# Start-up of the first layer: the first input tile is handled in two halves, and the first value matmuls are reordered by operand

A Trainium2 kernel in raw Bass, reviewed for correctness before it was run.

## The reference

~~~python
import jax, jax.numpy as jnp
from jax import lax
import numpy as np
D_MODEL = 1024
BATCH = 1
SEQ = 512
DEPTH = 2
DIL_GROUPS = ((128, 1), (512, 4), (2048, 16))
N_GROUPS = 3
A_HEADS = 8
A_HEAD_DIM = 64
A_WIDTH = N_GROUPS * A_HEADS * A_HEAD_DIM
A_OUT = A_HEADS * A_HEAD_DIM
ROT_DIM = A_HEAD_DIM // 4
ROPE_THETA = 500000.0
ATT_BLOCK = 128
NEG_INF = -1e30
R_HEADS = 4
R_KEY_DIM = 128
R_VAL_DIM = 256
R_QK = R_HEADS * R_KEY_DIM
R_V = R_HEADS * R_VAL_DIM
R_CHUNK = 128
R_ROT_BASE = 10000.0
D_FF = 4 * D_MODEL
NORM_EPS = 1e-6
_SIZES = (A_WIDTH, A_WIDTH, A_WIDTH, R_QK, R_QK, R_V, R_V, D_MODEL, D_MODEL)
D_IN = sum(_SIZES)
SPLIT_POINTS = tuple(sum(_SIZES[:i + 1]) for i in range(len(_SIZES) - 1))
kernel_name = "dilated_attn_retention_gated_hybrid"
def rmsnorm(x, g):
    xf = x.astype(jnp.float32)
    y = xf * lax.rsqrt(jnp.mean(xf * xf, axis=-1, keepdims=True) + NORM_EPS)
    return (y * g.astype(jnp.float32)).astype(x.dtype)
def rotary(x, pos, rot_dim, base):
    half = rot_dim // 2
    inv = 1.0 / (base ** (jnp.arange(half, dtype=jnp.float32) / half))
    ang = pos.astype(jnp.float32)[:, None] * inv[None, :]
    cos = jnp.cos(ang)[None, :, None, :]
    sin = jnp.sin(ang)[None, :, None, :]
    xr = x[..., :rot_dim].astype(jnp.float32)
    x1, x2 = xr[..., :half], xr[..., half:]
    rot = jnp.concatenate([x1 * cos - x2 * sin, x1 * sin + x2 * cos], axis=-1).astype(x.dtype)
    return jnp.concatenate([rot, x[..., rot_dim:]], axis=-1)
def dilated_group_attention(q, k, v, window, dilation):
    b, s, h, dh = q.shape
    span = dilation * ATT_BLOCK
    L = -(-s // span) * span
    n_sub = L // dilation
    nb = n_sub // ATT_BLOCK
    reach = window // dilation
    def to_blocks(t):
        t = jnp.pad(t, ((0, 0), (0, L - s), (0, 0), (0, 0)))
        t = t.reshape(b, n_sub, dilation, h, dh).transpose(0, 2, 3, 1, 4)
        return t.reshape(b, dilation, h, nb, ATT_BLOCK, dh)
    def with_prev(t):
        prev = jnp.pad(t, ((0, 0), (0, 0), (0, 0), (1, 0), (0, 0), (0, 0)))[:, :, :, :-1]
        return jnp.concatenate([prev, t], axis=-2)
    qb, kb, vb = to_blocks(q), to_blocks(k), to_blocks(v)
    kk, vv = with_prev(kb), with_prev(vb)
    scores = jnp.einsum('brhnqd,brhnkd->brhnqk', qb, kk).astype(jnp.float32) * (dh ** -0.5)
    qi = jnp.arange(ATT_BLOCK)[:, None]
    kj = jnp.arange(2 * ATT_BLOCK)[None, :]
    dist = qi + ATT_BLOCK - kj
    band = (dist >= 0) & (dist <= reach)
    blk = jnp.arange(nb)[:, None, None]
    mask = band[None] & ((blk > 0) | (kj >= ATT_BLOCK)[None])
    scores = jnp.where(mask, scores, NEG_INF)
    m = jnp.max(scores, axis=-1, keepdims=True)
    p = jnp.exp(scores - m)
    den = jnp.sum(p, axis=-1, keepdims=True)
    out = jnp.einsum('brhnqk,brhnkd->brhnqd', (p / den).astype(v.dtype), vv)
    lse = (m + jnp.log(den))[..., 0]
    def from_blocks(t):
        rest = t.shape[5:]
        t = t.reshape((b, dilation, h, n_sub) + rest)
        t = jnp.moveaxis(t, 3, 1)
        return t.reshape((b, L, h) + rest)[:, :s]
    return from_blocks(out), from_blocks(lse)
def retention(q, k, v):
    b, s, h, dk = q.shape
    dv = v.shape[-1]
    nc = s // R_CHUNK
    C = R_CHUNK
    lg = jnp.log1p(-(2.0 ** (-5.0 - jnp.arange(h, dtype=jnp.float32))))
    def chunks(t, d):
        return t.astype(jnp.float32).reshape(b, nc, C, h, d).transpose(0, 3, 1, 2, 4)
    qc = chunks(q, dk)
    kc = chunks(k, dk) * (dk ** -0.5)
    vc = chunks(v, dv)
    idx = jnp.arange(C, dtype=jnp.float32)
    diff = idx[:, None] - idx[None, :]
    decay = jnp.where(diff >= 0, jnp.exp(diff[None] * lg[:, None, None]), 0.0)
    zeta = jnp.exp((C - 1 - idx)[None, :] * lg[:, None])
    xi = jnp.exp((idx + 1)[None, :] * lg[:, None])
    chunk_decay = jnp.exp(C * lg)[None, :, None, None]
    inner_s = jnp.einsum('bhncd,bhnmd->bhncm', qc, kc) * decay[None, :, None]
    inner = jnp.einsum('bhncm,bhnme->bhnce', inner_s, vc)
    kv = jnp.einsum('bhncd,bhnce->bhnde', kc * zeta[None, :, None, :, None], vc)
    def step(state, kv_i):
        return state * chunk_decay + kv_i, state
    _, prev_states = lax.scan(step, jnp.zeros((b, h, dk, dv), jnp.float32), jnp.moveaxis(kv, 2, 0))
    prev_states = jnp.moveaxis(prev_states, 0, 2)
    cross = jnp.einsum('bhncd,bhnde->bhnce', qc * xi[None, :, None, :, None], prev_states)
    out = inner + cross
    return out.transpose(0, 2, 3, 1, 4).reshape(b, s, h, dv)
def hybrid_layer(x, g_mix, w_in, w_a, w_b, w_o, g_ffn, w_up, w_down):
    b, s, _ = x.shape
    pos = jnp.arange(s)
    hn = rmsnorm(x, g_mix)
    proj = hn @ w_in
    qa, ka, va, qr, kr, vr, gr, ga, gb = jnp.split(proj, SPLIT_POINTS, axis=-1)
    def heads_a(t):
        return t.reshape(b, s, N_GROUPS * A_HEADS, A_HEAD_DIM)
    qa = rotary(heads_a(qa), pos, ROT_DIM, ROPE_THETA).reshape(b, s, N_GROUPS, A_HEADS, A_HEAD_DIM)
    ka = rotary(heads_a(ka), pos, ROT_DIM, ROPE_THETA).reshape(b, s, N_GROUPS, A_HEADS, A_HEAD_DIM)
    va = va.reshape(b, s, N_GROUPS, A_HEADS, A_HEAD_DIM)
    outs, lses = [], []
    for gi, (window, dilation) in enumerate(DIL_GROUPS):
        o, l = dilated_group_attention(qa[:, :, gi], ka[:, :, gi], va[:, :, gi], window, dilation)
        outs.append(o.astype(jnp.float32))
        lses.append(l)
    wts = jax.nn.softmax(jnp.stack(lses, axis=0), axis=0)
    y_a = jnp.sum(wts[..., None] * jnp.stack(outs, axis=0), axis=0).astype(x.dtype)
    y_a = y_a.reshape(b, s, A_OUT) @ w_a
    qr = rotary(qr.reshape(b, s, R_HEADS, R_KEY_DIM), pos, R_KEY_DIM, R_ROT_BASE)
    kr = rotary(kr.reshape(b, s, R_HEADS, R_KEY_DIM), pos, R_KEY_DIM, R_ROT_BASE)
    ret = retention(qr, kr, vr.reshape(b, s, R_HEADS, R_VAL_DIM))
    ret = ret * lax.rsqrt(jnp.mean(ret * ret, axis=-1, keepdims=True) + NORM_EPS)
    y_b = (jax.nn.silu(gr.astype(jnp.float32)) * ret.reshape(b, s, R_V)).astype(x.dtype) @ w_b
    merged = jax.nn.sigmoid(ga) * y_a + jax.nn.sigmoid(gb) * y_b
    x = x + merged @ w_o
    h2 = rmsnorm(x, g_ffn)
    x = x + jnp.square(jax.nn.relu(h2 @ w_up)) @ w_down
    return x
def setup_inputs(seed: int = 0) -> dict:
    key = jax.random.key(seed)
    ks = jax.random.split(key, 10)
    f32 = jnp.float32
    def w(k, shape, fan_in):
        return jax.random.normal(k, shape, f32) * (fan_in ** -0.5)
    def gain(k, shape):
        return 1.0 + 0.05 * jax.random.normal(k, shape, f32)
    return {
        "x": jax.random.normal(ks[0], (BATCH, SEQ, D_MODEL), f32),
        "mix_norm": gain(ks[1], (DEPTH, D_MODEL)),
        "w_in": w(ks[2], (DEPTH, D_MODEL, D_IN), D_MODEL),
        "w_a": w(ks[3], (DEPTH, A_OUT, D_MODEL), A_OUT),
        "w_b": w(ks[4], (DEPTH, R_V, D_MODEL), R_V),
        "w_o": w(ks[5], (DEPTH, D_MODEL, D_MODEL), D_MODEL),
        "ffn_norm": gain(ks[6], (DEPTH, D_MODEL)),
        "w_up": w(ks[7], (DEPTH, D_MODEL, D_FF), D_MODEL),
        "w_down": w(ks[8], (DEPTH, D_FF, D_MODEL), D_FF),
        "final_norm": gain(ks[9], (D_MODEL,)),
    }
def reference(x, mix_norm, w_in, w_a, w_b, w_o, ffn_norm, w_up, w_down, final_norm):
    for layer in range(DEPTH):
        x = hybrid_layer(x, mix_norm[layer], w_in[layer], w_a[layer], w_b[layer], w_o[layer],
                         ffn_norm[layer], w_up[layer], w_down[layer])
    return rmsnorm(x, final_norm)
_drawn_inputs = setup_inputs
def setup_inputs(seed=0):
    import zlib
    import numpy as np
    out = dict(_drawn_inputs(seed))
    spreads = {}
    factors = {}
    for name, (base, spread) in spreads.items():
        noise = np.random.default_rng([zlib.crc32(name.encode()), seed]).standard_normal(out[name].shape)
        drawn = base * np.exp(spread * noise) if base else spread * noise
        out[name] = __import__('jax').numpy.asarray(drawn.astype(out[name].dtype))
    for name, factor in factors.items():
        out[name] = (out[name] * factor).astype(out[name].dtype)
    return out
~~~

## The kernel before

This version passed the check below.

Parts that the change does not touch are left out, as marked.

~~~python
from contextlib import ExitStack
import concourse.bass as bass
from concourse import mybir
P = 128
F32 = mybir.dt.float32
F32R = mybir.dt.float32r
BF16 = mybir.dt.bfloat16
ALU = mybir.AluOpType
ACT = mybir.ActivationFunctionType
EPS = 1e-6
HALVES = (slice(0, 1024), slice(1024, 2048))
SHUFFLE = [(i + 8 if i < 8 else i - 8) if i < 16 else i for i in range(32)]
UNIT_CREDIT = 4
MM_CREDIT = 4
BANK_CREDIT = 1
WARM = 14
def trunk(nc, a):
    S = a["x"].shape[1]
    D = a["x"].shape[2]
    DEPTH = a["w_in"].shape[0]
    KT = D // P
    TB = S // P
    FF = a["w_up"].shape[2]
    GROUPS, PAIRS = 3, 4
    DH = 64
    A_W = GROUPS * PAIRS * P
    HEADS = 2 * PAIRS
    RH, RV = 4, 256
    AW = PAIRS * P
    KA = AW // P
    CH = FF // D
    COL_QR = 3 * A_W
    COL_VR = COL_QR + 2 * RH * P
    COL_GR = COL_VR + RH * RV
    COL_GA = COL_GR + RH * RV
    COL_GB = COL_GA + D
    V_U, P_U, G_U, O_U, M_U = 2, 6, 4, 2, 8
# ... lines 38 to 42 left out
    LU = M0 + CH * M_U
    LQ = LU - P0
    with ExitStack() as ctx:
        def sb(name, shape, dt):
            return ctx.enter_context(nc.sbuf_tensor(name, shape, dt))
        def ps(name, cols):
            return ctx.enter_context(nc.psum_tensor(name, [P, cols], F32))
        def sem(name):
            return ctx.enter_context(nc.semaphore(name))
# ... lines 52 to 147 left out
        yo = ps("yo", S)
        rb = ps("rb", S)
        sigR = [qkR[:, 0, :], prob[:, 0, :]]
        sqR = [qkR[:, 1, :], prob[:, 1, :]]
        root = prob[:, 1, :]
        xbank = [sc[:, 0:S], sc[:, S:2 * S], pt[:, 0:S], pt[:, S:2 * S]]
        tbank = [yo[:], rb[:], pj[0][:], pj[1][:]]
        fbank = [xbank[0:2], xbank[2:4], [yo[:], pj[0][:]], [pj[1][:], rb[:]]]
        vbanks = [xbank, [yo[:], pj[0][:], pj[1][:], rb[:]], xbank]
        gains_in = sem("gains_in")
        mask_in = sem("mask_in")
        ident_in = sem("ident_in")
        tables_in = sem("tables_in")
        tables_done = sem("tables_done")
        const_set = sem("const_set")
        X_PIECES = ((0, 1), (1, 2), (2, 4), (4, 6), (6, 8))
        x_in = [sem(f"x_in{i}") for i in range(len(X_PIECES))]
        first_in = [sem(f"first_in{i}") for i in range(2)]
        first_hi = sem("first_hi")
        first_lo = sem("first_lo")
        x_spilled = sem("x_spilled")
        x_back = sem("x_back")
        x_turned = sem("x_turned")
        x_init = sem("x_init")
        gain_set = sem("gain_set")
        pairs_open = sem("pairs_open")
        landed = [sem(f"landed{i}") for i in range(2)]
        hi_done = sem("hi_done")
        lo_done = sem("lo_done")
        mm_done = sem("mm_done")
        bank_free = [sem(f"bank_free{i}") for i in range(2)]
        sq_done = sem("sq_done")
        sum_done = sem("sum_done")
        mean_done = sem("mean_done")
        std_done = sem("std_done")
        rstd_done = sem("rstd_done")
        diag_done = sem("diag_done")
# ... lines 185 to 256 left out
        ST_ORDER = (0, 1, 2, 3)
        ST_BANK = (0, 0, 0, S - P)
# ... lines 259 to 265 left out
        w_in_t = a["w_in"].rearrange("l (k p) (t c) -> l p k t c", p=P, c=P)
        w_in_next = a["w_in"][:, :, P:].rearrange("l (k p) (t c) -> l p k t c", p=P, c=P)
        w_in_u = a["w_in"].rearrange("l (k p) (t c) -> l p k t c", p=P, c=2 * P)
        w_in_v = a["w_in"].rearrange("l (k p) (t c) -> l p k t c", p=P, c=4 * P)
        w_a_u = a["w_a"].rearrange("l (k p) (t c) -> l p k t c", p=P, c=2 * P)
        w_b_u = a["w_b"].rearrange("l (k p) (t c) -> l p k t c", p=P, c=2 * P)
        w_o_u = a["w_o"].rearrange("l (k p) (t c) -> l p k t c", p=P, c=2 * P)
        w_up_u = a["w_up"].rearrange("l (k p) (t c) -> l p k t c", p=P, c=2 * P)
        w_down_u = a["w_down"].rearrange("l (f k p) (t c) -> l p f k t c", p=P, k=KT, c=2 * P)
        rstd_scratch = nc.dram_tensor("rstd_scratch", [S, 1], F32, kind="Internal").ap()
        scratch = nc.dram_tensor("stats_scratch", [S, 2 * 2], F32, kind="Internal").ap()
        x_scratch = nc.dram_tensor("x_scratch", [P, KT, S], F32, kind="Internal").ap()
        row_scratch = nc.dram_tensor("row_scratch", [2 * 2, S], F32, kind="Internal").ap()
        @block.sync
        def _(sp):
            def x_piece(i):
                c = slice(X_PIECES[i][0] * P, X_PIECES[i][1] * P)
                sp.dma_start(x_nat[:, :, c], a["x"].rearrange("b (t p) d -> p (b t) d", p=P)[:, :, c]).then_inc(x_in[i], 16)
            x_piece(0)
            def load(n, halves, opens=None):
                for i, (dst, src) in enumerate(halves):
                    sp.wait_ge(lo_done, (n - 1) * 2 + i + 1 + UNIT_CREDIT)
                    if opens and i == 0:
                        sp.sem_inc(opens, 1)
                    sp.dma_start(dst, src).then_inc(landed[i], 16)
            def pair(v, *ts):
                d = raw[:].rearrange("p (o k c) -> p o k c", o=2, c=P)
                return [(d[:, o], v[:, :, t, :]) for o, t in enumerate(ts)]
            def cols(v, t):
                d = raw[:].rearrange("p (k c) -> p k c", k=KT)
                return [(d[:, m:m + 4, :], v[:, m:m + 4, t, :]) for m in (0, 4)]
            def half_unit(n, v, t):
                d = raw[:].rearrange("p (k c) -> p k c", k=KT)
                sp.wait_ge(lo_done, (n - 1) * 2 + 1 + UNIT_CREDIT)
                sp.dma_start(d[:, 0:KA, :], v[:, 0:KA, t, :]).then_inc(landed[0], 16)
                sp.wait_ge(lo_done, (n - 1) * 2 + 2 + UNIT_CREDIT)
                sp.sem_inc(landed[1], 16)
            for l in range(0, DEPTH):
                def value_weights(g):
                    for u in range(V_U):
                        d = raw[:].rearrange("p (k c) -> p k c", k=4)
                        n = l * LU + V0 + g * V_U + u
                        for i in range(2):
                            sp.wait_ge(lo_done, (n - 1) * 2 + i + 1 + UNIT_CREDIT)
                            k = 4 * u + 2 * i
                            if n == 0 and i == 0:
                                for kk in range(2):
                                    sp.dma_start(d[:, kk:kk + 1, :],
                                                 w_in_v[l, :, kk:kk + 1, 2 * GROUPS + g, :]).then_inc(first_in[kk], 16)
                                    x_piece(1 + kk)
                                sp.sem_inc(landed[0], 16)
# ... lines 317 to 328 left out
                def x_out():
                    sp.wait_ge(h_ready, (2 * l + 1) * KT)
                    sp.dma_start(x_scratch, x[:]).then_inc(x_spilled, 16)
                def x_again():
# ... lines 333 to 342 left out
                def first_four(n, v, i):
                    loads = [(n + g, v[l], PAIRS * g + i, PAIRS * (GROUPS + g) + i) for g in range(GROUPS)]
                    return loads + [(n + 3, v[l], COL_QR // P + i, COL_QR // P + RH + i)]
                def load_pair(n, v, t0, t1, opens=None):
                    load(n, pair(v, t0, t1), opens)
                def last_two(i):
# ... lines 349 to 370 left out
                for i in range(0, PAIRS - 1):
                    J = l * PAIRS + i
# ... lines 373 to 380 left out
                last_two(PAIRS - 1)
                def gates(p, exchanges=None):
                    n = l * LU + G0 + p * G_U
                    load(n + 0, cols(w_in_u[l], COL_GA // 256 + p))
# ... lines 385 to 413 left out
        def _(act):
            nc.scalar.dma_start(ident[:], a["ident"]).then_inc(ident_in, 16)
            nc.scalar.dma_start(gains[:], a["gains"]).then_inc(gains_in, 16)
            act.wait_ge(const_set, 4)
            nc.scalar.copy(warm[:], eps[:])
            def hi_halves(n, s):
                for i, c in enumerate(HALVES):
                    act.wait_ge(landed[i], n * 16 + 16)
                    nc.scalar.copy(w_hi[s][:, c], raw[:, c]).then_inc(hi_done, 1)
            def ahead(l, base, per, i, u):
                n = l * LU + base + i * per + u + 1
# ... lines 425 to 430 left out
            def square(J, k):
                if k >= 2:
                    act.wait_ge(sum_done, J * (KT - 1) + max(k - 2, 1))
                nc.scalar.activation(sq[:, k % 2, :], x[:, k, :], ACT.Square).then_inc(sq_done, 1)
            def split(J, k):
                act.wait_ge(hn_done, J * KT + k + 1)
                nc.scalar.copy(h_hi[:, k, :], hn[:, k % 2, :]).then_inc(h_hi_done, 1)
            def by_residues(l, k):
                act.wait_ge(h_ready, l * 2 * KT + k + 1)
                nc.scalar.copy(res_hi[:, k, :].rearrange("p (r m) -> p r m", r=4), by_residue(h_hi[:, k, :]))
                nc.scalar.copy(res_lo[:, k, :].rearrange("p (r m) -> p r m", r=4),
                               by_residue(h_lo[:, k, :])).then_inc(res_done, 1)
            def rms(i):
                act.wait_ge(mean_done, i + 1)
                nc.scalar.activation(std[:], rb[:, 0:TB], ACT.Sqrt, bias=eps[:]).then_inc(std_done, 1)
            def x_copy(k):
                act.wait_ge(x_turned, k + 1)
                nc.scalar.copy(x[:, k, :], tbank[k % 4]).then_inc(x_init, 1)
            def x_square(k):
                act.wait_ge(x_init, k + 1)
                square(0, k)
            def hi_half(n, i):
                act.wait_ge(landed[i], n * 16 + 16)
                nc.scalar.copy(w_hi[n % 2][:, HALVES[i]], raw[:, HALVES[i]]).then_inc(hi_done, 1)
            x_copy(0)
            act.wait_ge(first_in[0], 16)
            nc.scalar.copy(w_hi[0][:, 0:512], raw[:, 0:512]).then_inc(first_hi, 1)
            split(0, 0)
            x_copy(1)
            act.wait_ge(first_in[1], 16)
            nc.scalar.copy(w_hi[0][:, 512:1024], raw[:, 512:1024]).then_inc(hi_done, 1)
            split(0, 1)
            x_square(0)
            nc.scalar.dma_start(mask[:], a["mask"]).then_inc(mask_in, 16)
            x_copy(2)
            hi_half(0, 1)
            for k in range(2, KT):
                split(0, k)
                x_square(k - 1)
                if k + 1 < KT:
                    x_copy(k + 1)
                if k == 3:
                    hi_half(1, 0)
                if k == 5:
                    hi_half(1, 1)
            x_square(KT - 1)
            for l in range(0, DEPTH):
                ahead(l, V0, V_U, 0, 0)
                ahead(l, V0, V_U, 0, 1)
                by_residues(l, 0)
# ... lines 481 to 491 left out
                def rot_in(i, u, o):
# ... lines 493 to 495 left out
                    if u < GROUPS:
                        nc.scalar.copy(rot[:], pj[o][:]).then_inc(bank_free[o], 1)
                    else:
                        nc.scalar.copy(rot[:], pj[o][:])
                        nc.scalar.copy(swp[0:64, :], pj[o][64:128, :])
                        nc.scalar.copy(swp[64:128, :], pj[o][0:64, :]).then_inc(bank_free[o], 1)
                def exp(J, j):
                    for hh in range(2):
# ... lines 504 to 521 left out
                def rows_copy(J):
                    act.wait_ge(rows_turned, J + 1)
                    nc.scalar.copy(rows, yo[0:2 * 2 * TB, 0:P]).then_inc(rows_out, 1)
                def vR_out(i, o):
                    act.wait_ge(mm_done, (l * LU + P0 + i * P_U + 4) * 2 + o + 1 + MM_CREDIT)
# ... lines 527 to 534 left out
                def key_high(J, o):
                    act.wait_ge(rot_out, J * 8 + 6 + o + 1 + 1)
                    act.wait_ge(x_spilled, l * 16 + 16)
                    nc.scalar.copy(qkR_hi[:, o, :], qkR[:, o, :]).then_inc(key_hi, 1)
                def st_high(J, j):
                    act.wait_ge(st_out, J * TB + ST_ORDER.index(j) + 1 + 1)
                    w = S - j * P
                    nc.scalar.copy(ST_hi[:, st0[j]:st0[j] + w], swp[:, 0:w]).then_inc(st_hi, 1)
                def ret_square(J, e):
                    act.wait_ge(ret_out, J * 2 + e + 1)
# ... lines 545 to 548 left out
                def ret_hi(J):
                    act.wait_ge(ret_sum, J + 1)
                    nc.scalar.copy(square_hi[:], sqR[0]).then_inc(ret_sum_hi, 1)
                def ret_root(J):
                    act.wait_ge(ret_mean, J + 1)
                    nc.scalar.activation(root, rb[:], ACT.Sqrt, bias=eps[:], scale=1.0 / RV).then_inc(ret_std, 1)
                def attend(i):
                    J = l * PAIRS + i
# ... lines 557 to 581 left out
                for i in range(0, PAIRS - 1):
                    J = l * PAIRS + i
# ... lines 584 to 608 left out
                def split_z(ks):
                    for k in ks:
                        nc.scalar.copy(z_hi[:, k, :], z[:, k, :]).then_inc(split_hi, 1)
                def gate(p, u, o):
                    act.wait_ge(bank_free[o], l * LQ + G0 - P0 + p * G_U + u + 1 + BANK_CREDIT)
                    dst = (sA, sB)[u]
                    nc.scalar.activation(dst[:, o, :], dst[:, o, :], ACT.Sigmoid).then_inc(gate_sigmoid, 1)
                def y_split(j):
                    act.wait_ge(y_done, l * PAIRS + j + 1 + 1)
                    nc.scalar.copy(y_hi[:, j, :], y[:, j, :]).then_inc(y_hi_done, 1)
                gate(0, 0, 0)
                act.wait_ge(z_done, l * KT + KT - 2)
# ... lines 621 to 651 left out
                def u_split(c, u, o):
                    t = 2 * u + o if u < 8 else 8 + o
                    act.wait_ge(relu2_done, (l * CH + c) * 8 + t + 1)
                    nc.scalar.copy(u_hi[:, t % 8, :], relu2[:, o, :]).then_inc(u_hi_done, 1)
                def up(c, u):
                    ahead(l, M0, M_U, c, u)
# ... lines 658 to 687 left out
        def _(pool):
# ... lines 689 to 692 left out
            for l in range(0, DEPTH):
                for i in range(0, PAIRS):
                    J = l * PAIRS + i
                    q = l * LQ + i * P_U
                    for u in range(4):
                        for o in range(2):
# ... lines 699 to 701 left out
                            nc.gpsimd.tensor_tensor(rcos[:], rot[:], cosA if u < 3 else cosR,
                                                    ALU.mult).then_inc(rot_cos, 1)
        @block.vector
        def _(dve):
# ... lines 706 to 715 left out
            def lo_half(n, s, i):
                c = HALVES[i]
                dve.wait_ge(hi_done, n * 2 + i + 1)
                nc.vector.tensor_tensor(w_lo[s][:, c], raw[:, c], w_hi[s][:, c], ALU.subtract).then_inc(lo_done, 1)
            def lo(n, s):
                for i in range(2):
                    lo_half(n, s, i)
            def scale(J, k, g):
                if k >= 2:
                    dve.wait_ge(h_ready, J * KT + k - 1)
                nc.vector.tensor_scalar(hn[:, k % 2, :], x[:, k, :], g[:, k:k + 1], None,
                                        ALU.mult).then_inc(hn_done, 1)
            def add_square(J, k):
                dve.wait_ge(sq_done, J * KT + k + 1)
                if k > 1:
                    dve.wait_ge(sum_done, J * (KT - 1) + k - 1)
                nc.vector.tensor_tensor(ssum[:], sq[:, 0, :] if k == 1 else ssum[:], sq[:, k % 2, :],
                                        ALU.add).then_inc(sum_done, 1)
            def split(J, k):
                dve.wait_ge(h_hi_done, J * KT + k + 1)
                nc.vector.tensor_tensor(h_lo[:, k, :], hn[:, k % 2, :], h_hi[:, k, :],
                                        ALU.subtract).then_inc(h_ready, 1)
            def scale_and_split(J, k, g):
                scale(J, k, g)
# ... lines 740 to 742 left out
            def scale_in_place(J, k, g):
                dve.wait_ge(sq_done, J * KT + k + 1)
                nc.vector.tensor_scalar(x[:, k, :], x[:, k, :], g[:, k:k + 1], None, ALU.mult).then_inc(hn_done, 1)
            def rms(i):
                dve.wait_ge(std_done, i + 1)
                nc.vector.reciprocal(rstd[:, 0:TB], std[:]).then_inc(rstd_done, 1)
                dve.wait_ge(rstd_done, i + 1)
            def rms_diag(l):
                for b in range(TB):
                    mm = nc.vector.tensor_scalar(diag[:, b, :], ident[:], rstd[:, b:b + 1], None, ALU.mult)
                mm.then_inc(diag_done, 1)
            def rms_spread(l):
                dve.wait_ge(spread_done, l + 1)
                nc.vector.tensor_copy(rstd_all[:], rb[:]).then_inc(rstd_all_done, 1)
                dve.wait_ge(rstd_all_done, 2 * l + 1)
            def rms_squared(l):
                dve.wait_ge(total_done, l + 1)
                nc.vector.tensor_scalar(rstd_all[:], rb[:], 1.0 / D, EPS, ALU.mult, ALU.add).then_inc(mean_sq, 1)
                dve.wait_ge(mean_sq, l + 1)
                nc.vector.reciprocal(rstd_all[:], rstd_all[:]).then_inc(rstd_all_done, 1)
                dve.wait_ge(rstd_all_done, 2 * l + 2)
            def x_scale(k):
                dve.wait_ge(x_init, k + 1)
                scale(0, k, gains[:, 0, :])
            dve.wait_ge(gains_in, 16)
            x_scale(0)
            dve.wait_ge(first_hi, 1)
            nc.vector.tensor_tensor(w_lo[0][:, 0:512], raw[:, 0:512], w_hi[0][:, 0:512],
                                    ALU.subtract).then_inc(first_lo, 1)
            split(0, 0)
            x_scale(1)
            dve.wait_ge(hi_done, 1)
            nc.vector.tensor_tensor(w_lo[0][:, 512:1024], raw[:, 512:1024], w_hi[0][:, 512:1024],
                                    ALU.subtract).then_inc(lo_done, 1)
            split(0, 1)
            x_scale(2)
            lo_half(0, 0, 1)
            for k in range(2, KT):
                split(0, k)
                if k >= 3:
                    add_square(0, k - 2)
                if k + 1 < KT:
                    x_scale(k + 1)
                if k == 3:
                    lo_half(1, 1, 0)
                if k == 5:
                    lo_half(1, 1, 1)
            add_square(0, KT - 2)
            add_square(0, KT - 1)
            dve.wait_ge(ident_in, 16)
            dve.wait_ge(mask_in, 16)
            for l in range(0, DEPTH):
                nc.vector.tensor_scalar(gain[:].rearrange("p w k -> p (w k)"),
                                        gains[:, l * 2 + 1:l * 2 + 3, :].rearrange("p w k -> p (w k)"), 1.0, None,
                                        ALU.mult).then_inc(gain_set, 1)
                if l > 0:
                    lo(l * LU + V0 + 1, 1)
# ... lines 800 to 802 left out
                for g in range(GROUPS):
                    if g > 0:
                        lo(l * LU + V0 + g * V_U + 2, 0)
                    for b in range(TB):
# ... lines 807 to 813 left out
                        nc.vector.tensor_scalar(vA[:, b, g * AW:(g + 1) * AW], vbanks[g][b],
                                                rstd[:, at_:at_ + 1], None, ALU.mult).then_inc(v_out, 1)
                    if g < GROUPS - 1:
                        lo(l * LU + V0 + g * V_U + 3, 1)
# ... lines 818 to 822 left out
                def rotary(i, u, o):
                    t = 2 * u + o
                    J = l * PAIRS + i
# ... lines 826 to 832 left out
                    nc.vector.tensor_tensor(swp[:], swp[:], sinA if u < GROUPS else sinR,
                                            ALU.mult).then_inc(rot_sin, 1)
                    dve.wait_ge(rot_sin, J * 8 + t + 1)
                    dve.wait_ge(rot_cos, J * 8 + t + 1)
# ... lines 837 to 859 left out
                def u_copy(J, jj):
# ... lines 861 to 865 left out
                    to = U[:, 0, jj * 2 * P:(jj + 1) * 2 * P].rearrange("p (j c) -> p j c", j=2)
                    nc.vector.tensor_scalar(to, own, 1.0, None, ALU.mult).then_inc(u_out, 1)
                    to = by_residue(U[:, 1, :])[:, 2 * jj:2 * jj + 2]
                    nc.vector.tensor_scalar(to, by_res, 1.0, None, ALU.mult).then_inc(u_out, 1)
                def shares_begin(J):
                    own, res = stats[:, 0:TB], other[:]
# ... lines 872 to 876 left out
                def shares_end(J):
                    own, res = stats[:, 0:TB], other[:]
                    dve.wait_ge(share_exp, J + 1)
                    nc.vector.tensor_tensor(own[:, :, 1, :], share[:, :, 0, :], own[:, :, 1, :], ALU.mult).then_inc(share_step, 1)
                    nc.vector.tensor_tensor(res[:, :, 1, :], share[:, :, 1, :], res[:, :, 1, :], ALU.mult).then_inc(share_step, 1)
                    dve.wait_ge(share_step, J * 4 + 2)
                    nc.vector.tensor_tensor(least[:], own[:, :, 1, :], res[:, :, 1, :], ALU.add).then_inc(share_step, 1)
# ... lines 884 to 886 left out
                    nc.vector.tensor_tensor(share, share, least[:].unsqueeze(2).to_broadcast([P, TB, 2, 2]),
                                            ALU.mult).then_inc(share_done, 1)
                def y_of(i):
                    return y[:, i, :]
                def y_sum(i):
                    J = l * PAIRS + i
                    dve.wait_ge(u_out, J * 4 + 4 + 4)
                    dve.wait_ge(share_in, J * 32 + 32)
                    for side in range(2):
                        nc.vector.tensor_tensor(U[:, side, :], U[:, side, :], spread_share[:, side, :],
                                                ALU.mult).then_inc(u_scaled, 1)
                    dve.wait_ge(u_scaled, J * 2 + 2)
                    nc.vector.tensor_tensor(y_of(i), U[:, 0, :], U[:, 1, :], ALU.add).then_inc(y_done, 1)
                def st_decayed(J, j):
# ... lines 901 to 904 left out
                    dst = swp[:, 0:w] if j < TB - 1 else ST_last[:]
                    nc.vector.tensor_tensor(dst, rb[:, ST_BANK[j]:ST_BANK[j] + w], decay[:, 0:w], ALU.mult).then_inc(st_out, 1)
                def key_low(J, o):
                    dve.wait_ge(key_hi, J * 2 + o + 1)
# ... lines 909 to 916 left out
                def vR_low(i, o):
                    J = l * PAIRS + i
# ... lines 919 to 946 left out
                def ret_scale(i, e):
                    J = l * PAIRS + i
# ... lines 949 to 954 left out
                def attend(i):
                    J = l * PAIRS + i
# ... lines 957 to 994 left out
                for i in range(0, PAIRS - 1):
                    J = l * PAIRS + i
# ... lines 997 to 1020 left out
                def gate(p, u, o):
                    dve.wait_ge(mm_done, (l * LU + G0 + p * G_U + u) * 2 + o + 1 + MM_CREDIT)
                    dve.wait_ge(m_ready, (l * 4 + p) * 2 + o + 1)
                    nc.vector.tensor_tensor((sA, sB)[u][:, o, :], pj[o][:], rstd_all[:],
                                            ALU.mult).then_inc(bank_free[o], 1)
                def merge(p):
                    J = l * 4 + p
                    n = l * LU + G0 + p * G_U
                    q = l * LQ + G0 - P0 + p * G_U
                    for u, dst in ((2, sB), (3, sA)):
                        for o in range(2):
# ... lines 1032 to 1035 left out
                            nc.vector.tensor_tensor(dst[:, o, :], pj[o][:], dst[:, o, :],
                                                    ALU.mult).then_inc(bank_free[o], 1)
                        if u == 2:
                            lo(n + 4, 0)
# ... lines 1040 to 1042 left out
                    for o in range(2):
                        at_ = 2 * p + o
                        mh, ml = m_hi[:, at_, :], m_lo[:, at_, :]
                        dve.wait_ge(merged, J * 2 + o + 1)
                        nc.vector.tensor_scalar(mh, sA[:, o, :], 1.0, None, ALU.mult).then_inc(m_hi_done, 1)
                        dve.wait_ge(m_hi_done, J * 2 + o + 1)
                        nc.vector.tensor_tensor(ml, sA[:, o, :], mh, ALU.subtract).then_inc(m_ready, 1)
# ... lines 1050 to 1065 left out
                dve.wait_ge(mm_done, (g0 + 2) * 2 + 1 + MM_CREDIT)
                nc.vector.tensor_tensor(sB[:, 0, :], pj[0][:], sB[:, 0, :], ALU.mult).then_inc(bank_free[0], 1)
                for j in range(1, PAIRS):
                    y_split(j)
# ... lines 1070 to 1088 left out
                def relu_square(c, u, o):
                    t = 2 * u + o if u < 8 else 8 + o
                    dve.wait_ge(bank_free[o], l * LQ + M0 - P0 + c * M_U + u + 1 + BANK_CREDIT)
                    nc.vector.tensor_tensor(relu2[:, o, :], relu[:, o, :], rstd_all[:], ALU.mult).then_inc(relu_scaled, 1)
                    dve.wait_ge(relu_scaled, (l * CH + c) * 8 + t + 1)
                    nc.vector.tensor_tensor(relu2[:, o, :], relu2[:, o, :], relu[:, o, :],
                                            ALU.mult).then_inc(relu2_done, 1)
                    dve.wait_ge(u_hi_done, (l * CH + c) * 8 + t + 1)
                    nc.vector.tensor_tensor(u_lo[:, t % 8, :], relu2[:, o, :], u_hi[:, t % 8, :],
# ... lines 1098 to 1125 left out
                                add_square(2 * l + 2, t)
                            scale_in_place(2 * l + 2, t, gain[:, 1, :])
            rms(DEPTH)
            for b in range(TB):
                dve.wait_ge(f_turned, b + 1)
                nc.vector.tensor_scalar(stage[:, b, S:D], fbank[b][1], rstd[:, b:b + 1], None,
                                        ALU.mult).then_inc(f_staged[1], 1)
        @block.tensor
        def _(pe):
            pe.sem_inc(mm_done, MM_CREDIT)
            pe.sem_inc(ret_mm, 2)
            pe.wait_ge(const_set, 1)
            def warm_up(n):
                for _ in range(n):
                    nc.tensor.matmul(rb[:, 0:P], ones[:], ones[:], start=True, stop=True)
            warm_up(WARM // 2)
            pe.wait_ge(ident_in, 16)
            pe.wait_ge(const_set, 4)
            def x_turn(k):
                for i, (k0, k1) in enumerate(X_PIECES):
                    if k == k0:
                        pe.wait_ge(x_in[i], 16)
                if k >= 4:
                    pe.wait_ge(x_init, k - 3)
                for b in range(TB):
                    last = nc.tensor.transpose(tbank[k % 4][:, b * P:(b + 1) * P], x_nat[:, b, k * P:(k + 1) * P],
                                               ident[:])
                last.then_inc(x_turned, 1)
            x_turn(0)
            warm_up(WARM // 2 + 2)
            x_turn(1)
            def mean(J):
                pe.wait_ge(sum_done, (J + 1) * (KT - 1))
                for b in range(TB):
                    mm = nc.tensor.matmul(rb[:, b:b + 1], ssum[:, b * P:(b + 1) * P], inv_d[:], start=True, stop=True)
                mm.then_inc(mean_done, 1)
            def total(l):
                pe.wait_ge(sum_done, (2 * l + 2) * (KT - 1))
                nc.tensor.matmul(rb[:], ones[:], ssum[:], start=True, stop=True).then_inc(total_done, 1)
            def spread(l):
                pe.wait_ge(diag_done, l + 1)
                for b in range(TB):
                    mm = nc.tensor.matmul(rb[:, b * P:(b + 1) * P], ones[:], diag[:, b, :], start=True, stop=True)
                mm.then_inc(spread_done, 1)
            def weights(n, half=1):
                pe.wait_ge(lo_done, n * 2 + half + 1 + UNIT_CREDIT)
            def three(out, s, wc, acts, first, last):
                nc.tensor.matmul(out, w_hi[s][:, wc], acts[0], start=first, stop=False)
                nc.tensor.matmul(out, w_hi[s][:, wc], acts[1], start=False, stop=False)
                return nc.tensor.matmul(out, w_lo[s][:, wc], acts[0], start=False, stop=last)
            def tile_half(s, o, acts, ks, kt=KT, ready=None, by_tile=False):
                for k in ks:
                    if ready:
# ... lines 1179 to 1181 left out
                               (acts[0][:, k, :], acts[1][:, k, :]), k == 0, k == kt - 1)
                if ks[-1] == kt - 1:
                    mm.then_inc(mm_done, 1)
            def unit(n, q, s, acts, kt=KT, ready=None, behind=(None, None)):
                def first(k):
                    if k % (KT // 2) == 0:
                        weights(n, k // (KT // 2))
                    if ready:
                        ready(k)
                for o in range(2):
                    pe.wait_ge(bank_free[o], q + BANK_CREDIT)
                    if o == 1 and kt < KT:
                        weights(n)
                    tile_half(s, o, acts, range(kt), kt, first if o == 0 else None)
                    if behind[o]:
                        behind[o]()
            h = (h_hi, h_lo)
            for l in range(DEPTH):
                def values_half(g, u):
                    for kk in range(4):
                        k = 4 * u + kk
                        n = l * LU + V0 + g * V_U + u
                        if n == 0 and kk == 0:
                            pe.wait_ge(first_lo, 1)
                        elif n == 0 and kk == 1:
                            weights(n, 0)
                        elif kk % 2 == 0:
                            weights(n, kk // 2)
                        if g == 0:
                            pe.wait_ge(h_ready, l * 2 * KT + k + 1)
                        elif g == 1:
                            pe.wait_ge(res_done, l * KT + k + 1)
                        w = slice(kk * 512, kk * 512 + 512)
                        for b in range(TB):
                            if k == 0 and g == 2:
                                pe.wait_ge(v_out, (l * GROUPS + 1) * TB + b + 1)
                            if k == 0 and g == 1:
                                if b == TB - 1:
                                    pe.wait_ge(std_done, l + 1)
                                elif l == 0:
                                    pe.wait_ge(x_init, KT)
                                elif b >= 1:
                                    pe.wait_ge(bank_free[b - 1], l * LQ + BANK_CREDIT)
                            out = vbanks[g][b]
                            if g == 0:
                                hh, hl = h_hi[:, k, b * P:(b + 1) * P], h_lo[:, k, b * P:(b + 1) * P]
                            else:
                                hh, hl = res_hi[:, k, b * P:(b + 1) * P], res_lo[:, k, b * P:(b + 1) * P]
                            nc.tensor.matmul(out, hh, w_hi[u][:, w], start=(k == 0), stop=False)
                            nc.tensor.matmul(out, hh, w_lo[u][:, w], start=False, stop=False)
                            mm = nc.tensor.matmul(out, hl, w_hi[u][:, w], start=False, stop=(k == KT - 1))
                            if k == KT - 1 and b < TB - 1:
                                mm.then_inc(v_done, 1)
                        if n == 0:
                            for t in ((2, 3), (4, 5), (6, 7), ())[kk]:
                                x_turn(t)
                    mm.then_inc(mm_done, 2)
                values_half(0, 0)
                values_half(0, 1)
                mean(2 * l)
                for g in range(1, GROUPS):
                    values_half(g, 0)
                    values_half(g, 1)
                pe.wait_ge(v_out, (l * GROUPS + 3) * TB)
                spread(l)
                def queries_keys(i, behind=(None, None)):
                    for u in range(GROUPS):
                        for o in range(2):
                            pe.wait_ge(bank_free[o], l * LQ + i * P_U + u + BANK_CREDIT)
                            weights(l * LU + P0 + i * P_U + u, o)
                            tile_half(u % 2, o, h, range(KT), by_tile=True)
                            if u == 0 and behind[o]:
                                behind[o]()
                def scores(J, j):
# ... lines 1256 to 1277 left out
                def values(i, jj):
                    J = l * PAIRS + i
# ... lines 1280 to 1296 left out
                def st(i, j):
                    J = l * PAIRS + i
# ... lines 1299 to 1308 left out
                    nc.tensor.matmul(out, qkR_hi[:, 1, k], qkR_lo[:, 0, q], start=False, stop=False)
                    nc.tensor.matmul(out, qkR_lo[:, 1, k], qkR_hi[:, 0, q], start=False, stop=True).then_inc(st_mm, 1)
                def ret(i, e):
                    J = l * PAIRS + i
# ... lines 1313 to 1328 left out
                def ret_ones(J):
                    pe.wait_ge(ret_sum_lo, J + 1)
                    pe.wait_ge(ret_out, J * 2 + 2)
                    nc.tensor.matmul(rb[:], ones[:].bitcast(F32R), square_hi[:], start=True, stop=False)
                    nc.tensor.matmul(rb[:], ones[:].bitcast(F32R), square_lo[:], start=False, stop=True).then_inc(ret_mean, 1)
                def share_rows(J):
                    pe.wait_ge(share_done, J + 1)
                    nc.tensor.matmul(yo[:, 0:P], shares[:], ident[:], start=True, stop=True).then_inc(rows_turned, 1)
                def attend(i):
                    J = l * PAIRS + i
# ... lines 1339 to 1388 left out
                for i in range(PAIRS - 1):
                    J = l * PAIRS + i
# ... lines 1391 to 1464 left out
_INS = ["x", "w_in", "w_a", "w_b", "w_o", "w_up", "w_down"]
def kernel(**inputs):
# ... lines 1467 to 1477 left out
    for name, v in arrays.items():
        feeds[f"in_{name}"] = v
        aps[name] = nc.dram_tensor(f"in_{name}", v.shape, mybir.dt.from_np(v.dtype), kind="ExternalInput").ap()
    aps["out"] = nc.dram_tensor("out_x", shape, F32, kind="ExternalOutput").ap()
# ... lines 1482 to 1485 left out
~~~

## The change

The change shortens the time before the first useful matmul. The first 128 columns of `x` arrive as two DMAs of two row blocks each, and each half is transposed, copied, scaled and copied into `h_hi` on its own, the first half under new `half_*` semaphores. For the first two k-tiles of the first value group, a new `values_tile` issues all high-by-high products first, then the `w_lo` products, then the `h_lo` products, so that each matmul waits only for the operand it uses. `x_turn(1)` and the later transposes fill the gaps between these matmuls.

~~~diff
--- before.py
+++ after.py
@@ -162,8 +162,13 @@
         const_set = sem("const_set")
         X_PIECES = ((0, 1), (1, 2), (2, 4), (4, 6), (6, 8))
         x_in = [sem(f"x_in{i}") for i in range(len(X_PIECES))]
         first_in = [sem(f"first_in{i}") for i in range(2)]
+        half_in = sem("half_in")
+        half_turned = sem("half_turned")
+        half_copied = sem("half_copied")
+        half_scaled = sem("half_scaled")
+        half_split = sem("half_split")
         first_hi = sem("first_hi")
         first_lo = sem("first_lo")
         x_spilled = sem("x_spilled")
         x_back = sem("x_back")
@@ -280,9 +285,11 @@
         def _(sp):
             def x_piece(i):
                 c = slice(X_PIECES[i][0] * P, X_PIECES[i][1] * P)
                 sp.dma_start(x_nat[:, :, c], a["x"].rearrange("b (t p) d -> p (b t) d", p=P)[:, :, c]).then_inc(x_in[i], 16)
-            x_piece(0)
+            x_by_block = a["x"].rearrange("b (t p) d -> p (b t) d", p=P)
+            sp.dma_start(x_nat[:, 0:2, 0:P], x_by_block[:, 0:2, 0:P]).then_inc(half_in, 16)
+            sp.dma_start(x_nat[:, 2:4, 0:P], x_by_block[:, 2:4, 0:P]).then_inc(x_in[0], 16)
             def load(n, halves, opens=None):
                 for i, (dst, src) in enumerate(halves):
                     sp.wait_ge(lo_done, (n - 1) * 2 + i + 1 + UNIT_CREDIT)
                     if opens and i == 0:
@@ -451,15 +458,22 @@
                 square(0, k)
             def hi_half(n, i):
                 act.wait_ge(landed[i], n * 16 + 16)
                 nc.scalar.copy(w_hi[n % 2][:, HALVES[i]], raw[:, HALVES[i]]).then_inc(hi_done, 1)
-            x_copy(0)
+            A, B = slice(0, 2 * P), slice(2 * P, 4 * P)
+            act.wait_ge(half_turned, 1)
+            nc.scalar.copy(x[:, 0, A], tbank[0][:, A]).then_inc(half_copied, 1)
+            act.wait_ge(x_turned, 1)
+            nc.scalar.copy(x[:, 0, B], tbank[0][:, B]).then_inc(x_init, 1)
             act.wait_ge(first_in[0], 16)
             nc.scalar.copy(w_hi[0][:, 0:512], raw[:, 0:512]).then_inc(first_hi, 1)
-            split(0, 0)
-            x_copy(1)
+            act.wait_ge(half_scaled, 1)
+            nc.scalar.copy(h_hi[:, 0, A], hn[:, 0, A]).then_inc(half_split, 1)
+            act.wait_ge(hn_done, 1)
+            nc.scalar.copy(h_hi[:, 0, B], hn[:, 0, B]).then_inc(h_hi_done, 1)
             act.wait_ge(first_in[1], 16)
             nc.scalar.copy(w_hi[0][:, 512:1024], raw[:, 512:1024]).then_inc(hi_done, 1)
+            x_copy(1)
             split(0, 1)
             x_square(0)
             nc.scalar.dma_start(mask[:], a["mask"]).then_inc(mask_in, 16)
             x_copy(2)
@@ -764,17 +778,21 @@
             def x_scale(k):
                 dve.wait_ge(x_init, k + 1)
                 scale(0, k, gains[:, 0, :])
             dve.wait_ge(gains_in, 16)
-            x_scale(0)
+            A, B = slice(0, 2 * P), slice(2 * P, 4 * P)
+            dve.wait_ge(half_copied, 1)
+            nc.vector.tensor_scalar(hn[:, 0, A], x[:, 0, A], gains[:, 0, 0:1], None, ALU.mult).then_inc(half_scaled, 1)
+            dve.wait_ge(x_init, 1)
+            nc.vector.tensor_scalar(hn[:, 0, B], x[:, 0, B], gains[:, 0, 0:1], None, ALU.mult).then_inc(hn_done, 1)
             dve.wait_ge(first_hi, 1)
             nc.vector.tensor_tensor(w_lo[0][:, 0:512], raw[:, 0:512], w_hi[0][:, 0:512],
                                     ALU.subtract).then_inc(first_lo, 1)
             split(0, 0)
-            x_scale(1)
             dve.wait_ge(hi_done, 1)
             nc.vector.tensor_tensor(w_lo[0][:, 512:1024], raw[:, 512:1024], w_hi[0][:, 512:1024],
                                     ALU.subtract).then_inc(lo_done, 1)
+            x_scale(1)
             split(0, 1)
             x_scale(2)
             lo_half(0, 0, 1)
             for k in range(2, KT):
@@ -1140,21 +1158,23 @@
                     nc.tensor.matmul(rb[:, 0:P], ones[:], ones[:], start=True, stop=True)
             warm_up(WARM // 2)
             pe.wait_ge(ident_in, 16)
             pe.wait_ge(const_set, 4)
-            def x_turn(k):
+            def x_turn(k, blocks=range(TB)):
                 for i, (k0, k1) in enumerate(X_PIECES):
-                    if k == k0:
+                    if k == k0 and i > 0:
                         pe.wait_ge(x_in[i], 16)
                 if k >= 4:
                     pe.wait_ge(x_init, k - 3)
-                for b in range(TB):
+                for b in blocks:
                     last = nc.tensor.transpose(tbank[k % 4][:, b * P:(b + 1) * P], x_nat[:, b, k * P:(k + 1) * P],
                                                ident[:])
-                last.then_inc(x_turned, 1)
-            x_turn(0)
-            warm_up(WARM // 2 + 2)
-            x_turn(1)
+                last.then_inc(x_turned if blocks[-1] == TB - 1 else half_turned, 1)
+            pe.wait_ge(half_in, 16)
+            x_turn(0, range(0, 2))
+            pe.wait_ge(x_in[0], 16)
+            x_turn(0, range(2, 4))
+            warm_up(3)
             def mean(J):
                 pe.wait_ge(sum_done, (J + 1) * (KT - 1))
                 for b in range(TB):
                     mm = nc.tensor.matmul(rb[:, b:b + 1], ssum[:, b * P:(b + 1) * P], inv_d[:], start=True, stop=True)
@@ -1196,17 +1216,43 @@
                     if behind[o]:
                         behind[o]()
             h = (h_hi, h_lo)
             for l in range(DEPTH):
+                def values_tile(k):
+                    w = slice(k * 512, k * 512 + 512)
+                    if k == 0:
+                        pe.wait_ge(first_hi, 1)
+                        pe.wait_ge(half_split, 1)
+                    else:
+                        pe.wait_ge(hi_done, 1)
+                        pe.wait_ge(h_hi_done, k + 1)
+                    for b in range(TB):
+                        if k == 0 and b == 2:
+                            x_turn(1)
+                            pe.wait_ge(h_hi_done, 1)
+                        nc.tensor.matmul(vbanks[0][b], h_hi[:, k, b * P:(b + 1) * P], w_hi[0][:, w],
+                                         start=(k == 0), stop=False)
+                    if k == 0:
+                        pe.wait_ge(first_lo, 1)
+                    else:
+                        weights(0, 0)
+                    for b in range(TB):
+                        nc.tensor.matmul(vbanks[0][b], h_hi[:, k, b * P:(b + 1) * P], w_lo[0][:, w],
+                                         start=False, stop=False)
+                    pe.wait_ge(h_ready, k + 1)
+                    for b in range(TB):
+                        nc.tensor.matmul(vbanks[0][b], h_lo[:, k, b * P:(b + 1) * P], w_hi[0][:, w],
+                                         start=False, stop=False)
                 def values_half(g, u):
                     for kk in range(4):
                         k = 4 * u + kk
                         n = l * LU + V0 + g * V_U + u
-                        if n == 0 and kk == 0:
-                            pe.wait_ge(first_lo, 1)
-                        elif n == 0 and kk == 1:
-                            weights(n, 0)
-                        elif kk % 2 == 0:
+                        if n == 0 and kk < 2:
+                            values_tile(kk)
+                            for t in ((2, 3), (4, 5))[kk]:
+                                x_turn(t)
+                            continue
+                        if kk % 2 == 0:
                             weights(n, kk // 2)
                         if g == 0:
                             pe.wait_ge(h_ready, l * 2 * KT + k + 1)
                         elif g == 1:
@@ -1231,11 +1277,11 @@
                             nc.tensor.matmul(out, hh, w_lo[u][:, w], start=False, stop=False)
                             mm = nc.tensor.matmul(out, hl, w_hi[u][:, w], start=False, stop=(k == KT - 1))
                             if k == KT - 1 and b < TB - 1:
                                 mm.then_inc(v_done, 1)
-                        if n == 0:
-                            for t in ((2, 3), (4, 5), (6, 7), ())[kk]:
-                                x_turn(t)
+                        if n == 0 and kk == 2:
+                            x_turn(6)
+                            x_turn(7)
                     mm.then_inc(mm_done, 2)
                 values_half(0, 0)
                 values_half(0, 1)
                 mean(2 * l)
~~~

## The check

The check is the build for the chip, then a run in the instruction-level simulator with its race detector on. The run must end, and the outputs must be finite and agree with the reference within bounds. The ways it can end:

A. it passes
B. a data race: two accesses to the same memory (SBUF, PSUM or DRAM) that nothing orders, a PSUM bank conflict among them
C. a semaphore race: a wait that different increments can meet, or an increment or clear that is not ordered with a wait and can change what the wait sees
D. deadlock or hang: instructions wait on each other for ever, whether the build finds the cycle, the simulator stops, or the run times out
E. NaN or inf turns up in an output or on the way
F. wrong values: finite, but they differ from the reference by more than the check allows
G. a read of memory that was never written or still holds another tile's data, or an access out of bounds
H. the build refuses the kernel: no space, an operand or instruction that the hardware rules do not allow, or a check of the builder such as low-precision accumulation
I. the chip stops the program with an error

## The review, before the run

**PSUM bank of `tbank[0]`: least trusted.**
- `yo = ps("yo", S)` is 512 fp32 columns, or 2 KiB per partition, which is exactly one bank. `tbank[0]` is `yo[:]`.
- PE now runs `x_turn(0, range(0, 2))` into columns 0:256 and increments `half_turned`. Then it waits only for `x_in[0]` and runs `x_turn(0, range(2, 4))` into columns 256:512.
- ACT waits `half_turned >= 1` and runs `nc.scalar.copy(x[:, 0, A], tbank[0][:, A])`, which reads columns 0:256 of that bank on all 128 partitions.
- `half_copied` is awaited only by DVE. PE does not wait for it, nor for `x_init`, before the second pair of transposes.
- The ACT read and the PE write are therefore unordered. They touch disjoint bytes but the same bank and the same quadrants. The Trainium skill's PSUM page counts that as a collision even for disjoint columns.
- Overlap in time is likely. The two half DMAs are issued back to back, so `x_in[0]` should be met about when the first two transposes finish, and ACT starts its copy then.
- The old code read the bank only after all four transposes (`x_turned`), and reuse by `x_turn(4)` waits for `x_init`.
- The other visible start-up code keeps PE and its readers apart bank by bank: `std_done` before `rb` is reused, `v_out` per bank, and `fbank` with a separate bank per reader.

**Semaphore counts.**
- `half_in` and `x_in[0]` each get 16 from one DMA. They are separate semaphores, so neither wait can be met by the other transfer.
- `blocks[-1] == TB - 1` sends the first pair to `half_turned` and the second to `x_turned`. `x_turned` still rises once per tile.
- `x_init`, `hn_done` and `h_hi_done` each rise once for k = 0, on half B. Later thresholds are unchanged.
- `weights(0, 0)` needs `lo_done >= 5`, the credit of 4 plus the second quarter. Later `weights(n, 1)` is unchanged.
- `mm` for `mm.then_inc(mm_done, 2)` is set in kk = 2 and 3, so the `continue` does no harm.

**Progress.**
- ACT now calls `x_copy(1)` after the `hi_done` copy. It needs `x_turned >= 2`, which comes from `x_turn(1)` inside `values_tile(0)`.
- That point needs `first_hi`, `half_split` and `x_in[1]`, all produced earlier on ACT or by SP without depending on `x_copy(1)`.
- DVE moves `x_scale(1)` behind the `lo_done` step. That step needs only `hi_done >= 1`, which ACT issues before `x_copy(1)`.
- `x_turn(4)` to `x_turn(7)` need `x_init` 1 to 4, all reached before ACT needs those tiles. No cycle.

**SBUF orderings.**
- `h_hi` half A is guarded by `half_split`, and half B by `h_hi_done >= 1` before b = 2.
- DVE `split(0, 0)` reads both halves after `h_hi_done`. ACT wrote half A earlier in its order, the same reliance `by_residues` already has.
- `x_square(0)` reads both halves of `x` after `x_init >= 1`, again after both ACT copies.
- `hn[:, 0, :]` is overwritten by `scale(0, 2)` only after `h_ready >= 1`, which follows both ACT reads.
- `w_hi` quarters are guarded by `first_hi` and `hi_done`; `w_lo` quarters by `first_lo` and `lo_done`.

**Accumulation and numerics.**
- Each b has its own bank in `xbank`. `start=(k == 0)` is only on the first product, and the remaining eleven products of the two tiles use `start=False` and `stop=False`. k = 7 still stops the group.
- `x_turn(1)` writes `rb`, outside those banks, and follows `warm_up(3)` in PE order.
- The three products are the same as before, only reordered.

**Shapes and resources.** `x_by_block[:, 0:2, 0:P]` matches `x_nat[:, 0:2, 0:P]`, and `gains[:, 0, 0:1]` is the old scalar. Five more semaphores is a small addition.

The only open suspicion is the unordered PE write and ACT read within `yo`. No line closes it. A detector that compares only bytes would let it through.

Chances: A 27%, B 64%, C 2%, D 2%, E 0.5%, F 1.5%, G 1%, H 1%, I 1%.

Forecast: B.

## The result

The version failed with a data race.

~~~text
PsumBankConflict: PSUM bank conflict (core 0): Activation READ(yo) and the earlier PE WRITE(yo) both use PSUM bank 6, partitions 0-31, and nothing orders them: the earlier instruction is PE instruction #11 and engine Activation is only synchronized with PE instructions through #9. Two engines may not access one 2048-byte PSUM bank within the same 32-partition quadrant at the same time, reads included and whether or not their bytes overlap (here partitions 0-127 on PE and 0-127 on Activation): the bank is one single-ported RAM per partition and the hardware does not arbitrate. On trn2 the NEFF runs to completion and NRT reports TRAINIUM_NC_ERROR_TYPE_PSUM_COLLISION (NRT_EXEC_COMPLETED_WITH_ERR, code 1004), a colliding read can return corrupted data and a colliding Activation or DVE write is mostly dropped; measured for every pairing of a PE write, an Activation read or write and a DVE read or write in one block, clean across quadrants and across banks. Order the two with a semaphore wait, or put them on different banks. (neuron-cc's scheduler fences such pairs, in a pass concourse does not run; Tile serializes the accesses to each PSUM bank.)
Prior Instruction I-6751 :  PE Matmult out=[dt.float32@yo_set+384:[[512, 128], [1, 128]]] in=[dt.float32@ident_set:[[128, 128], [1, 128]], dt.float32@x_nat_86_set+3072:[[4096, 128], [1, 128]]] start_tensor_calc=True stop_tensor_calc=True is_transpose=True tile_size=(128, 128) tile_position=(0, 0)  update:S[x_turned]++1
Current Instruction I-891 : ACT TensorCopy wait:S[half_turned]>=1 out=[dt.float32@x_set:[[4096, 128], [1, 256]]] in=[dt.float32@yo_set:[[512, 128], [1, 256]]]  update:S[half_copied]++1
~~~

## The repair

A later version passed the same check. Against the failing version:

~~~diff
--- before.py
+++ after.py
@@ -457,19 +457,19 @@
                 act.wait_ge(x_init, k + 1)
                 square(0, k)
             def hi_half(n, i):
                 act.wait_ge(landed[i], n * 16 + 16)
                 nc.scalar.copy(w_hi[n % 2][:, HALVES[i]], raw[:, HALVES[i]]).then_inc(hi_done, 1)
             A, B = slice(0, 2 * P), slice(2 * P, 4 * P)
             act.wait_ge(half_turned, 1)
             nc.scalar.copy(x[:, 0, A], tbank[0][:, A]).then_inc(half_copied, 1)
             act.wait_ge(x_turned, 1)
-            nc.scalar.copy(x[:, 0, B], tbank[0][:, B]).then_inc(x_init, 1)
+            nc.scalar.copy(x[:, 0, B], tbank[2][:, B]).then_inc(x_init, 1)
             act.wait_ge(first_in[0], 16)
             nc.scalar.copy(w_hi[0][:, 0:512], raw[:, 0:512]).then_inc(first_hi, 1)
             act.wait_ge(half_scaled, 1)
             nc.scalar.copy(h_hi[:, 0, A], hn[:, 0, A]).then_inc(half_split, 1)
             act.wait_ge(hn_done, 1)
             nc.scalar.copy(h_hi[:, 0, B], hn[:, 0, B]).then_inc(h_hi_done, 1)
             act.wait_ge(first_in[1], 16)
             nc.scalar.copy(w_hi[0][:, 512:1024], raw[:, 512:1024]).then_inc(hi_done, 1)
             x_copy(1)
@@ -1159,20 +1159,21 @@
             warm_up(WARM // 2)
             pe.wait_ge(ident_in, 16)
             pe.wait_ge(const_set, 4)
             def x_turn(k, blocks=range(TB)):
                 for i, (k0, k1) in enumerate(X_PIECES):
                     if k == k0 and i > 0:
                         pe.wait_ge(x_in[i], 16)
                 if k >= 4:
                     pe.wait_ge(x_init, k - 3)
+                bank = tbank[k % 4] if blocks[0] == 0 else tbank[2]
                 for b in blocks:
-                    last = nc.tensor.transpose(tbank[k % 4][:, b * P:(b + 1) * P], x_nat[:, b, k * P:(k + 1) * P],
+                    last = nc.tensor.transpose(bank[:, b * P:(b + 1) * P], x_nat[:, b, k * P:(k + 1) * P],
                                                ident[:])
                 last.then_inc(x_turned if blocks[-1] == TB - 1 else half_turned, 1)
             pe.wait_ge(half_in, 16)
             x_turn(0, range(0, 2))
             pe.wait_ge(x_in[0], 16)
             x_turn(0, range(2, 4))
             warm_up(3)
             def mean(J):
                 pe.wait_ge(sum_done, (J + 1) * (KT - 1))
~~~

## Which parts matter

Each of these was run through the same check:

- only the part of the repair at lines 466 to 466 (from `nc.scalar.copy(x[:, 0, B], tbank[0][:, B]).then_inc(x_init, 1)`) of the failing version: read memory that it had not written, or went out of bounds ("RuntimeError: Attempt to read data for psum tensor pj0 (id: 1) accessed memory that's uninitialized")
- only the part of the repair at lines 1168 to 1169 (from `for b in blocks:`) of the failing version: read memory that it had not written, or went out of bounds ("RuntimeError: Attempt to read data for psum tensor yo (id: 5) accessed memory that's uninitialized")

## Why

**The fault.** `yo` is declared by `yo = ps("yo", S)`. With S = 512 fp32 columns it fills one 2 KiB PSUM bank, which the message calls bank 6. `tbank[0]` is `yo[:]`. The change splits the first tile's turn into two halves of that one bank:

- PE runs `x_turn(0, range(0, 2))` into columns 0:256. Its last transpose increments `half_turned`.
- PE then runs `pe.wait_ge(x_in[0], 16)`, which waits for a DMA and not for ACT. It goes on with `x_turn(0, range(2, 4))` into columns 256:512.
- ACT runs `act.wait_ge(half_turned, 1)` and then `nc.scalar.copy(x[:, 0, A], tbank[0][:, A])`, which reads columns 0:256.

The increment of `half_turned` orders ACT's read after the first pair of transposes only. Nothing orders the read against the second pair. `half_copied` is awaited by DVE alone. In the version before, all four transposes came before `x_turned`, and ACT read only after that.

**The message.** The prior instruction writes `yo_set+384` from `x_nat_86_set+3072` and updates `x_turned`. Column 384 is block b = 3, and 3 × 1024 = 3072 is block 3 of `x_nat` at k = 0, so it is the last transpose of the second pair. The current instruction waits `half_turned` and reads 256 columns of `yo` into `x`.

The instruction numbers fit as well. If PE matmuls are counted from one, `warm_up(WARM // 2)` gives 7, the first pair is #8 and #9, and the second pair is #10 and #11. ACT is synchronised through #9, and the conflicting write is #11. The bytes are disjoint, but the bank and the quadrants are the same, and both engines cover partitions 0-127.

**The repair.** `bank = tbank[k % 4] if blocks[0] == 0 else tbank[2]` and the use of `bank` in the transpose send the second pair to `tbank[2]`, which is `pj[0]`. ACT's copy of half B now reads `tbank[2][:, B]`. While ACT reads `yo`, PE writes a different bank, so the overlap is kept and the conflict is gone. This is a cure, not a silencing.

The new use of `pj[0]` is also ordered. Its next writer is `x_turn(2)`, after `values_tile(0)`, which waits `h_hi_done >= 1`. That count follows `hn_done`, which DVE increments only after `x_init >= 1`, the increment on ACT's copy of half B. `yo` is written again by `x_turn(4)`, which comes after the wait on `half_split` in `values_tile(0)`. That increment follows `half_scaled` and so `half_copied`. Full-tile calls have `blocks[0] == 0` and keep their old bank.

**The parts.** Both edits are needed, because they are the two ends of one move. With only the ACT line, ACT reads columns of `pj0` that nothing has written yet. With only the PE lines, ACT reads columns 256:512 of `yo` that nothing has written yet. The runs report an uninitialised read of `pj0` and one of `yo`, without naming the columns.

**Not settled.** The run shows that nothing orders the pair. It does not show that they would meet in the same cycle. Making PE wait for `half_copied` before the second pair would also order the two accesses, at the price of the overlap; not run.

## On a chip

Yes, if the two accesses overlap in time: the Trainium skill's page "PSUM — Partial Sum Buffer" reports that a TensorE write against a ScalarE read in one bank and quadrant raises `PSUM_COLLISION` (status 1004) even at disjoint columns, and that colliding reads mostly return wrong data. Here that could put wrong values into `x`. How often they would overlap on a chip is not shown; the code only shows that nothing prevents it.

## The review in hindsight

The review was right, in both the letter and the place. The deciding step was "`half_copied` is awaited only by DVE. PE does not wait for it, nor for `x_init`, before the second pair of transposes", joined with the size of `yo` as exactly one bank. It judged the pair by bank and quadrant and not by bytes.

Two small flaws had no bearing on the result, and a third point concerns weight.
- "the remaining eleven products of the two tiles" is miscounted. Each b receives three products for k = 0 and three for k = 1, so five remain after the one with `start`.
- The list of "other visible start-up code" includes `v_out` and `fbank`, which belong to the layer loop and to the final stage.
- The closing remark, that a detector comparing only bytes would let the pair through, is true as a condition, and the review left 27% on a pass. The detector in this run works by bank and quadrant, and its message rests on the missing order, not on the overlap in time that the review argued was likely.

## What to carry to other kernels

When a producer's step into PSUM is split so that a consumer can start on the first part, check whether both parts still lie in one bank. A semaphore on the first part orders the reader after that part only, so look for what keeps the writer's next part apart from the reader: another bank, another 32-partition quadrant, or a wait on the reader. If the second part moves to another bank, move writer and reader together, and check who used that bank before, who writes it next and what each of those writers waits for.
